# A change to a kernel

A Trainium2 kernel in raw Bass. Each change is traced through the code before it is run; then its result is given, and at the end why.

## The inputs

From the reference program:

~~~python
D_MODEL = 1024
BATCH = 1
SEQ = 256
DEPTH = 2
ATTN_HEADS = 8
HEAD_DIM = 64
ATTN_WIDTH = ATTN_HEADS * HEAD_DIM
CONV_GROUPS = 8
CONV_WIDTH = D_MODEL - ATTN_WIDTH
CONV_KERNEL = 31
MIX_IN = 3 * ATTN_WIDTH + 2 * CONV_WIDTH
ROPE_THETA = 10000.0
MOBA_BLOCK = 256
MOBA_TOPK = 3
MOBA_Q_CHUNK = 32
PEER_HEADS = 8
PEER_NKEYS = 128
PEER_EXPERTS = PEER_NKEYS * PEER_NKEYS
PEER_QDIM = 256
PEER_HALF = PEER_QDIM // 2
PEER_TOPK = 16
PEER_TOK_CHUNK = 128
DEEPNORM_ALPHA = (2 * DEPTH) ** 0.25
DEEPNORM_BETA = (8 * DEPTH) ** -0.25
LN_EPS = 1e-5
kernel_name = "hymba_moba_conformer_peer_deepnorm"
_drawn_inputs = setup_inputs
def setup_inputs(seed: int = 0) -> dict:
    key = jax.random.key(seed)
    ks = jax.random.split(key, 16)
    f32 = jnp.float32
    x = jax.random.normal(ks[0], (BATCH, SEQ, D_MODEL), f32)
    col_scale = jnp.concatenate([
        jnp.ones((2 * ATTN_WIDTH,), f32),
        jnp.full((ATTN_WIDTH,), DEEPNORM_BETA, f32),
        jnp.ones((2 * CONV_WIDTH,), f32)])
    w_in = jax.random.normal(ks[1], (DEPTH, D_MODEL, MIX_IN), f32) * D_MODEL ** -0.5 * col_scale
    conv_w = jax.random.normal(ks[2], (DEPTH, CONV_KERNEL, CONV_WIDTH), f32) * CONV_KERNEL ** -0.5
    conv_b = 0.01 * jax.random.normal(ks[3], (DEPTH, CONV_WIDTH), f32)
    conv_ln_g = 1.0 + 0.01 * jax.random.normal(ks[4], (DEPTH, CONV_WIDTH), f32)
    conv_ln_b = 0.01 * jax.random.normal(ks[5], (DEPTH, CONV_WIDTH), f32)
    w_out = jax.random.normal(ks[6], (DEPTH, D_MODEL, D_MODEL), f32) * D_MODEL ** -0.5 * DEEPNORM_BETA
    ln1_g = 1.0 + 0.01 * jax.random.normal(ks[7], (DEPTH, D_MODEL), f32)
    ln1_b = 0.01 * jax.random.normal(ks[8], (DEPTH, D_MODEL), f32)
    peer_wq = jax.random.normal(ks[9], (DEPTH, D_MODEL, PEER_HEADS * PEER_QDIM), f32) * D_MODEL ** -0.5
    peer_keys = jax.random.normal(ks[10], (DEPTH, PEER_HEADS, 2, PEER_NKEYS, PEER_HALF), f32) * PEER_HALF ** -0.5
    peer_u = jax.random.normal(ks[11], (DEPTH, PEER_EXPERTS, D_MODEL), f32) * D_MODEL ** -0.5
    peer_v = jax.random.normal(ks[12], (DEPTH, PEER_EXPERTS, D_MODEL), f32) * DEEPNORM_BETA
    ln2_g = 1.0 + 0.01 * jax.random.normal(ks[13], (DEPTH, D_MODEL), f32)
    ln2_b = 0.01 * jax.random.normal(ks[14], (DEPTH, D_MODEL), f32)
    return {"x": x, "w_in": w_in, "conv_w": conv_w, "conv_b": conv_b,
            "conv_ln_g": conv_ln_g, "conv_ln_b": conv_ln_b, "w_out": w_out,
            "ln1_g": ln1_g, "ln1_b": ln1_b, "peer_wq": peer_wq, "peer_keys": peer_keys,
            "peer_u": peer_u, "peer_v": peer_v, "ln2_g": ln2_g, "ln2_b": ln2_b}
def setup_inputs(seed=0):
    import zlib
    import numpy as np
    out = dict(_drawn_inputs(seed))
    spreads = {}
    factors = {'conv_b': 2.841, 'conv_ln_g': 3.419, 'conv_ln_b': 3.476}
    for name, (base, spread) in spreads.items():
        noise = np.random.default_rng([zlib.crc32(name.encode()), seed]).standard_normal(out[name].shape)
        drawn = base * np.exp(spread * noise) if base else spread * noise
        out[name] = __import__('jax').numpy.asarray(drawn.astype(out[name].dtype))
    for name, factor in factors.items():
        out[name] = (out[name] * factor).astype(out[name].dtype)
    return out
~~~

## The kernel

This version passes the check below. Parts that the changes do not touch are left out, as marked.

~~~python
from contextlib import ExitStack
import numpy as np
import concourse.bass as bass
from concourse import mybir
P = 128
SEQ, D, DEPTH = 256, 1024, 2
HEADS, DH = 8, 64
AW = HEADS * DH
CW = D - AW
TAPS = 31
PH, NK, TOPK = 8, 128, 16
HC = 2 * PH
ALPHA = (2 * DEPTH) ** 0.25
EPS = 1e-5
SCALE = DH ** -0.5
MASKED = -1e30
LOWEST = -3e38
TT = SEQ // P
KC = D // P
CT = CW // P
PAIRS = HEADS // 2
HALF = D // 2
AG0 = 0
QKV0 = AG0 + 2 * CT
WO0 = QKV0 + 3 * (KC // 2)
WQ0 = WO0 + KC
U0 = WQ0 + HC
V0 = U0 + NK
TILES = V0 + NK
# ... lines 30 to 36 stand in the diff
LEAST = 2.0 ** -100
EXPONENT = 0x7F800000
LN_REACH = float(D) ** 0.5
HI_LEAD, LO_LEAD = 3, 2
WHI_LEAD, WLO_LEAD = 2, 1
GROUP = 8
GROUPS = SEQ // GROUP
GROUP_TILES = NK // 2 // GROUPS
TURN_GROUPS = RING // GROUP_TILES
TABLE_BLOCKS = 6
SHIFTS, SHIFTED = 4, 3
STRIP = P // SHIFTS
WINDOW = 288
TAP_STEPS = (2, 8, 8)
assert SHIFTS * TAP_STEPS[-1] == TAPS + 1
PE_SHARE = SHIFTS * TAP_STEPS[0]
REACH = [SHIFTS * (steps - 1) + SEQ for steps in TAP_STEPS]
assert max(REACH) + SHIFTS - 1 <= WINDOW
PER_CHUNK = TAPS + 3
TOTALS = CW // STRIP
DVE_TAPS = ((0, 0, 4, 3, 4, 4, 4, 3), (4, 6, 4, 6, 2, 0, 6, 4))
# ... lines 58 to 61 left out
TOP_GROUPS = 4
# ... lines 63 to 102 left out
    def ended(self, turn, turns=1):
        assert turn.n == turn.per_turn, (turn.n, turn.per_turn)
        self.n += turns * turn.n
def build(nc, x_in, stream, keys_t, conv_p, ln_p, rope, causal, x1_dram, out):
    f32, f32r, u32, bf16, f16 = (mybir.dt.float32, mybir.dt.float32r, mybir.dt.uint32,
                                 mybir.dt.bfloat16, mybir.dt.float16)
    ALU, ACT = mybir.AluOpType, mybir.ActivationFunctionType
    X = mybir.AxisListType.X
    ds = bass.ds
    ctx = ExitStack()
    with ctx:
        start = (nc.sbuf_base + 31) // 32 * 32
        used = [start]
        def place(name, shape, dt=f32, at=None):
            size = int(np.prod(shape[1:])) * (2 if dt in (bf16, f16) else 4)
            if at is None:
                at = used[0]
                used[0] += size
            return nc.alloc_sbuf_tensor_at(name, shape, dt, offset=at)
        raw = place("raw", [P, RING, D])
# ... lines 123 to 129 stand in the diff
        def gate_tables(name, at):
            return (place("onehots" + name, [P, GROUP, 3 * SEG], f16, at=at + 3072),
                    place("gated" + name, [P, PARTS, GROUP, SEG], f16, at=at))
        tables_1 = gate_tables("_1", x_at)
        i_t = place("i_t", [P, SEQ, 3, 2], f16, at=x_at + 6144)
        used[0] = x_at + 6144 + SEQ * 3 * 2 * 2
        ident = place("ident", [P, P])
        iota = place("iota", [P, P])
        key_block = place("key_blocks", [P, 5, SEG], f16)
        gate_part = place("gate_part", [P, GROUPS, PARTS, GROUP, 2], f16)
        pad = used[0]
        sums_of = place("bound_sums", [P, P], bf16)
        bound = place("unit_bound", [P, UNIT_SLOTS])
        unit = place("unit_power", [P, UNIT_SLOTS])
        to_half = place("to_half", [P, UNIT_SLOTS])
        from_half = place("from_half", [P, UNIT_SLOTS])
        x_peak = place("x_peak", [P, 8])
        ident_h = place("ident_h", [P, P], f16)
        squares = place("unit_squares", [P, 2])
        assert used[0] <= pad + 1152
        used[0] = pad + 1152
# ... lines 151 to 157 stand in the diff
        small = place("small", [P, 160])
        act = used[0]
        h = place("h", [P, NK * SEQ])
        assert used[0] <= nc.sbuf_top, used[0]
        h_blocks = h[:, :].rearrange("p (b t) -> p b t", t=SEQ)
        gate_slots = ((tables_1, gate_tables("_2u", act + (NK - TABLE_BLOCKS) * SEQ * 4)),
                      (tables_1, gate_tables("_2v", act)))
        def inside(name, at, shape, dt=f32):
            assert at + int(np.prod(shape[1:])) * 4 <= NK * SEQ * 4
            return place(name, shape, dt, at=act + at)
        ln2_g, ln2_b = inside("ln2_g", 0, [P, D]), inside("ln2_b", 4096, [P, D])
        ln1_g, ln1_b = inside("ln1_g", 8192, [P, D]), inside("ln1_b", 12288, [P, D])
        rope_sb = inside("rope_sb", 16384, [P, TT, 2, DH])
        conv_sb = inside("conv_sb", 18944, [P, CT, TAPS + 3])
        u_pad = inside("u_pad", 19968, [P, CT, WINDOW])
        acc = inside("conv_acc", 24576, [P, CT, SEQ])
        xc = inside("conv_centred", 28672, [P, CT, SEQ])
        sq = inside("conv_squares", 32768, [P, CT, SEQ])
        sg = inside("sigmoid", 36864, [P, CT, SEQ])
        chunk_sums = inside("chunk_sums", 36864, [P, 2, SEQ])
        rstd = inside("conv_rstd", 40960, [P, 2, SEQ])
        q_sb = inside("q_rotated", 43008, [P, TT, AW])
        k_sb = inside("k_rotated", 47104, [P, TT, AW])
        m1, m2 = inside("rope_cos_part", 51200, [P, AW]), inside("rope_sin_part", 53248, [P, AW])
        v_sb = inside("v", 55296, [P, TT, AW])
        q_t = [inside(f"q_t_of_head{e}", at, [P, PAIRS, SEQ]) for e, at in enumerate((59392, 86016))]
        k_t = inside("k_t", 63488, [P, PAIRS, SEQ])
        four_taps = inside("four_taps_of_strips", 68608, [P, SHIFTS, SHIFTED * PER_CHUNK - SHIFTS])
        tri_f = inside("causal_f", 67584, [P, P])
        pr = inside("probs", 73728, [P, PROBS_RING, 3 * P])
        p_t = inside("probs_t", 79872, [P, PROBS_RING, 3 * P])
        shifted = [inside(f"shifted_u{n}", at, [P, SHIFTS, WINDOW])
                   for n, at in enumerate((73728, 86016, 90624))]
        spread = [inside(f"spread_taps{n}", at, [P, SHIFTS, TAP_STEPS[n], STRIP])
                  for n, at in enumerate((79872, 95232, 99328))]
        mixed = inside("mixed", 104320, [P, KC, 2, SEQ], f32r)
        res = inside("residual", 120832, [P, TT, D])
        early_raw = inside("early_raw", 36864, [P, EARLY, D])
# ... lines 196 to 201 stand in the diff
        top_iu = inside("top_index_u", t0 + 2048, [P, TT, HC, TOPK], u32)
        sg_rest = inside("topk_rest", t0 + 4096, [P, TT, TOP_GROUPS, NK])
        top_v = inside("top_values", t0 + 9216, [P, TT, HC, TOPK])
        top_i = inside("top_index", t0 + 11264, [P, TT, HC, TOPK])
        best_v = inside("best_values", t0 + 13312, [P, TT, PH, TOPK])
        best_c = inside("best_places", t0 + 14336, [P, TT, PH, TOPK], u32)
        gate = inside("gates", t0 + 15360, [P, TT, PH, TOPK])
        comb = inside("pair_sums", t0, [P, PAIR_HEADS * TT, SUMS])
        comb_rest = inside("pair_sums_rest", t0 + 4096, [P, PAIR_HEADS * TT, SUMS])
        matched = inside("matched_keys", 77824, [P, TOPK, TT * PH, 2, TOPK], f16)
        key_sums = inside("key_sums", 77824 + MATCH_SUMS * 1024, [P, MATCH_SUMS, 2, TT, PH * TOPK],
                          f16)
        def late(name, n, dt=f32):
            return inside(name, s_at + 1024 * n, [P, TT, PH, TOPK], dt)
        row_u, col_u = late("row_place", 2, u32), late("column_place", 3, u32)
        row_f, col_f, narrow_u, narrow_f = late("row_place_f", 4), late("column_place_f", 5), late("narrow_place", 6, u32), late("narrow_place_f", 7)
        is_narrow, place_f = late("is_narrow", 8), late("place_f", 9)
        places = inside("row_and_column", s_at, [P, TT * PH, 2, TOPK])
        gate_sum = inside("gate_sums", s_at + 10752, [P, TT, PH])
# ... lines 221 to 241 left out
        raw_in = [signal(f"raw_in{j}", (TILES - HALF_TILES) // RING, 16) for j in range(RING)]
        unit_in = [signal(f"unit_in{s}", 2 * len(range(s, UNITS - EARLY // 2, UNIT_SEMS)), 16)
                   for s in range(UNIT_SEMS)]
        early_in = [signal(f"early_raw_in{q}", 2, 16) for q in range(EARLY // 2)]
        squared, summed_ps = signal("unit_squared", UNITS), signal("unit_sum_ps", UNITS)
        bound_made = signal("unit_bound_made", UNITS)
        power_made, unit_made = signal("unit_power_made", UNITS), signal("unit_made", UNITS)
# ... lines 249 to 252 left out
        lo_done = [signal(f"lo_done{j}", TILES // RING) for j in range(RING)]
        tile_used = signal("tile_used", TILES, primed=RING)
# ... lines 255 to 288 left out
        four_taps_in = signal("four_taps_in", SHIFTS, 16)
        strips_summed = signal("strip_sums", SHIFTS - 1)
        spread_made, conv_ps = signal("spread_taps_made", SHIFTED), signal("conv_ps", SHIFTED)
        conv_out = signal("conv_ps_out", 2)
        qp_done, sp_ps = signal("peer_q_done", HC), signal("peer_scores_ps", TT * 4)
        s_done = signal("peer_scores_done", TT * 4)
        best_done, gate_exp = signal("best_done", 1), signal("gate_exp", 1)
        chosen, chosen_ps = signal("chosen", 1), signal("chosen_t_ps", TT)
        tables = signal("chosen_tables", TT)
        gelu_done = signal("gelu_done", NK, primed=RING)
        hot_done, gated_done = signal("onehots_done", 2 * GROUPS), signal("gated_done", 2 * GROUPS)
        blocks_made = signal("key_blocks_made", 5)
        g_ps, w_done = signal("gate_matrix_ps", 2 * GROUPS), signal("w_done", 2 * GROUPS, primed=2)
        whi_done, wlo_done = signal("w_hi_done", NK), signal("w_lo_done", NK)
        out_done = signal("out_done", 1, 16)
        act_held = ctx.enter_context(nc.semaphore("act_held"))
        pe_held = ctx.enter_context(nc.semaphore("pe_held"))
        dve_held = ctx.enter_context(nc.semaphore("dve_held"))
        pool_held = ctx.enter_context(nc.semaphore("pool_held"))
        dve_steps = ctx.enter_context(nc.semaphore("dve_steps"))
# ... lines 309 to 318 stand in the diff
            return early_in[q] if 2 * q < EARLY else unit_in[(q - EARLY // 2) % UNIT_SEMS]
        def unit_loaded(layer, q):
            before = 0 if 2 * q < EARLY else (q - EARLY // 2) // UNIT_SEMS
            return unit_loads(q)(layer, 2 * (before + 1))
        block = ctx.enter_context(nc.Block())
        @block.sync
        def _(sp):
            def load(turn, rows, j):
                sp.wait_ge(*lo_done[j](0, turn))
                sp.dma_start(raw[:, j, :], stream[ds((RING * rows + j) * P, P), :])\
                  .then_inc(*raw_in[j].one)
            sp.dma_start(raw[:, 0, :], stream[0:P, :]).then_inc(*raw_in[0].one)
            for t in range(TT):
                sp.dma_start(x[:, t, :], x_in[t * P:(t + 1) * P, :]).then_inc(*x_loaded[t].one)
            for j in range(1, RING):
                sp.dma_start(raw[:, j, :], stream[j * P:(j + 1) * P, :]).then_inc(*raw_in[j].one)
            turns = TILES // RING
            attn, conv = WO0 // RING, WO0 // RING + 1
            for layer in range(DEPTH):
                first = layer * turns
                if layer:
                    sp.wait_ge(*tile_used(layer - 1, TILES))
                sp.dma_start(conv_sb[:, :, :], conv_p[ds(layer * P, P), :]).then_inc(*conv_in.one)
                for s in range(SHIFTS):
                    column = (CT - SHIFTED) * PER_CHUNK + s
                    sp.dma_start(four_taps[s * STRIP:(s + 1) * STRIP, :, :],
                                 conv_p[ds(layer * P, P),
                                        column:column + SHIFTED * PER_CHUNK - SHIFTS]
                                 .rearrange("(b c) n -> c b n", c=STRIP))\
                      .then_inc(*four_taps_in.one)
                sp.dma_start(rope_sb[:, :, :, :], rope).then_inc(*rope_in.one)
                with sp.Fori(first + 1, first + attn) as turn:
                    for j in range(RING):
                        load(turn, turn, j)
                for turn, rows in ((attn, conv), (conv, attn)):
                    for j in range(RING):
                        load(first + turn, first + rows, j)
                for f in range(HALF_TILES):
                    n = WQ0 + f
# ... lines 358 to 368 stand in the diff
                    sp.dma_start(raw_of(f), stream[ds((layer * TILES + n) * P, P), :])\
                      .then_inc(*unit_loads(f // 2).one)
                with sp.Fori(first + V0 // RING, first + turns + (layer + 1 < DEPTH)) as turn:
                    for j in range(RING):
                        load(turn, turn, j)
            for t in range(TT):
                for c in range(2):
                    cols = slice(c * HALF, (c + 1) * HALF)
                    sp.wait_ge(*x_ready(DEPTH - 1, 2 * t + c + 1))
                    sp.dma_start(out[t * P:(t + 1) * P, cols], x[:, t, cols])\
                      .then_inc(*out_done.one)
            sp.wait_ge(*out_done(0, 2 * TT))
        @block.gpsimd
        def _(pool):
            nc.gpsimd.iota(iota[:, :], pattern=[[1, P]], base=0, channel_multiplier=0,
                           allow_small_or_imprecise_dtypes=True)
            nc.gpsimd.memset(ones[:, :], 1.0 / CW)
            nc.gpsimd.memset(tri_f[:, :], 0.0)
            nc.gpsimd.memset(ident[:, :], 0.0).then_inc(*pool_setup.one)
            pool.wait_ge(*pool_setup(0, 1))
# ... lines 389 to 404 left out
            for layer in range(DEPTH):
# ... lines 406 to 418 left out
                for q in range(UNITS):
                    slot = slice(q % UNIT_SLOTS, q % UNIT_SLOTS + 1)
# ... lines 421 to 439 left out
        def _(act):
            act.wait_ge(*consts_made(0, 1))
            for _ in range(RING):
                act.sem_inc(gelu_done.sem, 1)
            for layer in range(DEPTH):
                def head(turn, j):
                    turn, j = turn + j // RING, j % RING
                    after = 0 if turn < WQ0 // RING else HALF_TILES // RING
                    act.wait_ge(*raw_in[j](layer, turn - after + 1))
                    act.wait_ge(*tile_used(layer, RING * turn + (j - RING + 1)))
                    nc.scalar.activation(hi[:, j, :], raw[:, j, :], ACT.Copy).then_inc(*hi_done.one)
                def slot_of(f):
                    return slice(f // 2 % UNIT_SLOTS, f // 2 % UNIT_SLOTS + 1)
                def half_head(f):
                    n = WQ0 + f
                    act.wait_ge(*unit_made(layer, f // 2 + 1))
                    act.wait_ge(*tile_used(layer, n - RING + 1))
                    nc.scalar.activation(half_w[:, n % RING, 0, :], raw_of(f), ACT.Copy,
                                         scale=to_half[:, slot_of(f)]).then_inc(*hi_done.one)
                def square(q):
# ... lines 460 to 466 stand in the diff
                    if f < HALF_TILES:
                        half_head(f)
                    else:
                        head(0, WQ0 + f)
                def x_head(layer, done, t, c):
                    act.wait_ge(*xt_ps(layer, done + 2 * t + c + 1))
                    src = ring_banks[2 * t + c][:, :].rearrange("p (k t) -> p k t", k=4)
                    here = slice(4 * c, 4 * c + 4), 0, slice(t * P, (t + 1) * P)
                    if done:
                        act.wait_ge(*x_unit(layer, 4))
                        nc.scalar.activation(xt_half[:, here[0], here[1], here[2]], src, ACT.Copy,
                                             scale=x_peak[:, 5:6]).then_inc(*xt_hi.one)
                    else:
                        nc.scalar.activation(xt[:, here[0], here[1], here[2]], src, ACT.Copy)\
                          .then_inc(*xt_hi.one)
                def root(which, t):
                    act.wait_ge(*ln_meaned(layer, TT * which + t + 1))
                    nc.scalar.activation(ln_spare[:, :], res[:, t, :], ACT.Square,
                                         bias=ln_mean[:, t:t + 1],
# ... lines 486 to 488 left out
                    nc.scalar.activation(ln_std[:, t:t + 1], ln_squares[:, t:t + 1], ACT.Sqrt,
                                         scale=1.0 / D, bias=eps[:, :]).then_inc(*ln_root.one)
# ... lines 491 to 526 left out
                for n in range(AG0, QKV0):
                    head(0, n + HI_LEAD)
                    c = (n - AG0) // 2
                    if (n - AG0) % 2:
                        act.wait_ge(*tile_used(layer, n + 1))
# ... lines 532 to 564 left out
                head(0, WO0 - 1)
                act.dma_start(ln1_g[:, :], ln_p[ds(layer * 4, 1), :].to_broadcast([P, D]))\
                   .then_inc(*ln1_in.one)
                act.dma_start(ln1_b[:, :], ln_p[ds(layer * 4 + 1, 1), :].to_broadcast([P, D]))\
# ... lines 569 to 588 left out
                nc.scalar.activation(sq[:, :, :], xc[:, :, :], ACT.Square)\
                  .then_inc(*sq_done.one)
                sums_from_ps(1)
                head(0, WO0)
# ... lines 593 to 612 left out
                act.wait_ge(*tile_used(layer, WO0))
# ... lines 614 to 618 left out
                head(0, WO0 + 1)
                for g in range(HEADS):
# ... lines 621 to 625 left out
                    if g < 2:
                        head(0, WO0 + 2 + g)
                    if g >= 2 and g % 2 == 0:
                        pv_heads(g // 2 - 1)
                        head(0, WO0 + PAIRS + g // 2 - 1)
                act.dma_start(keys_sb[:, :, :], keys_t[ds(layer * P, P), :]).then_inc(*keys_in.one)
                square(0)
                pv_heads(PAIRS - 1)
                head(0, WQ0 - 1)
                square(1)
                nc.scalar.preload_act_table(ACT.Sqrt)
                root(0, 0)
                half_head(0)
                half_head(1)
                x_head(layer, 4, 0, 0)
                root(0, 1)
                x_head(layer, 4, 0, 1)
                x_head(layer, 4, 1, 0)
                x_head(layer, 4, 1, 1)
                half_head(2)
                square(2)
                def score_group(c):
                    for t in range(TT):
                        act.wait_ge(*sp_ps(layer, TT * c + t + 1))
                        at = (t * HC + c * TOP_GROUPS) * NK
                        nc.scalar.activation(s_sb[:, at:at + TOP_GROUPS * NK],
                                             ring_banks[(TT * c + t) % 4][:, :], ACT.Copy)\
                          .then_inc(*s_done.one)
                for n in range(WQ0, U0):
                    half_head(n - WQ0 + HI_LEAD)
                    act.wait_ge(*tile_used(layer, n + 1))
# ... lines 657 to 666 stand in the diff
                            act.dma_start(x1_dram[t * P:(t + 1) * P, :], x[:, t, :])\
                               .then_inc(*x1_kept.one)
                    if n > WQ0 and (n - WQ0) % TOP_GROUPS == 0:
                        score_group((n - WQ0) // TOP_GROUPS - 1)
                nc.scalar.preload_act_table(ACT.Gelu)
                def u_turn(i, before_last=None, after_first=None):
                    for j in range(RING):
                        b = RING * i + j
                        f = U0 - WQ0 + b
                        next_head(f + HI_LEAD)
                        if after_first and j == 1:
                            after_first()
                        if before_last and j == RING - 1:
                            before_last()
                        act.wait_ge(*tile_used(layer, U0 + b + 1))
# ... lines 682 to 689 stand in the diff
                act.wait_ge(*best_done(layer, 1))
                nc.scalar.activation(gate[:, :, :, :], gate[:, :, :, :], ACT.Exp)\
                  .then_inc(*gate_exp.one)
                nc.scalar.preload_act_table(ACT.Gelu)
                for i in range(EXP_TURN, G_TURN):
                    u_turn(i)
                act.wait_ge(*tables(layer, TT))
                for i in range(G_TURN, LAST):
                    u_turn(i)
                def w_head(i, j):
                    i, j = i + j // RING, j % RING
                    act.wait_ge(*tile_used(layer, RING * i + (V0 + j - RING + 1)))
                    nc.scalar.activation(ws[:, j, 0, :], h[:, ds(i * (RING * SEQ) + j * SEQ, SEQ)],
                                         ACT.Copy).then_inc(*whi_done.one)
                def first_w_heads():
                    act.wait_ge(*w_done(layer, GROUPS))
                    act.wait_ge(*squared(layer, UNITS))
                    for b in range(WHI_LEAD):
                        nc.scalar.activation(ws[:, b, 0, :], h[:, b * SEQ:(b + 1) * SEQ],
# ... lines 709 to 726 left out
                act.dma_start(ln2_g[:, :], ln_p[ds(layer * 4 + 2, 1), :].to_broadcast([P, D]))\
                   .then_inc(*ln2_in.one)
                act.dma_start(ln2_b[:, :], ln_p[ds(layer * 4 + 3, 1), :].to_broadcast([P, D]))\
# ... lines 730 to 744 left out
        def _(dve):
# ... lines 746 to 760 left out
            vec.tensor_copy(ident_h[:, :], ident[:, :]).then_inc(*masks_made.one)
            vec.tensor_copy(tri[:, :], tri_f[:, :]).then_inc(*masks_made.one)
            for layer in range(DEPTH):
                step = Steps(dve, dve_steps, layer * DVE_STEPS, DVE_STEPS)
                def rest(turn, j):
                    turn, j = turn + j // RING, j % RING
                    dve.wait_ge(*hi_done(layer, RING * turn + (j + 1)))
                    vec.tensor_tensor(lo[:, j, :], raw[:, j, :], hi[:, j, :].bitcast(f32),
                                      ALU.subtract).then_inc(*lo_done[j].one)
                def bound_of(q):
                    dve.wait_ge(*summed_ps(layer, q + 1))
                    src = unit_bank(q)
                    slot = slice(q % UNIT_SLOTS, q % UNIT_SLOTS + 1)
                    vec.tensor_scalar(bound[:, slot].bitcast(u32), src.bitcast(u32), 1, EXPONENT,
                                      ALU.logical_shift_right, ALU.bitwise_and)\
                       .then_inc(*bound_made.one)
                def half_rest(f):
                    n, slot = WQ0 + f, f // 2 % UNIT_SLOTS
                    dve.wait_ge(*hi_done(layer, n + 1))
                    here = half_w[:, n % RING]
# ... lines 781 to 788 stand in the diff
                    else:
                        rest(0, n)
                def x_rests(done):
                    for t, c in ((0, 0), (0, 1), (1, 0), (1, 1)):
                        dve.wait_ge(*xt_hi(layer, done + 2 * t + c + 1))
                        src = ring_banks[2 * t + c][:, :].rearrange("p (k t) -> p k t", k=4)
                        if done:
                            here = xt_half[:, 4 * c:4 * c + 4, :, t * P:(t + 1) * P]
                            vec.scalar_tensor_tensor(here[:, :, 1, :], src, x_peak[:, 5:6],
                                                     here[:, :, 0, :], ALU.mult, ALU.subtract)\
                               .then_inc(*xt_lo.one)
                        else:
                            here = xt[:, 4 * c:4 * c + 4, :, t * P:(t + 1) * P]
                            vec.tensor_tensor(here[:, :, 1, :], src, here[:, :, 0, :].bitcast(f32),
                                              ALU.subtract).then_inc(*xt_lo.one)
                def layer_norm(which, gain, shift, last):
                    halves = [slice(c * HALF, (c + 1) * HALF) for c in range(2)]
                    def summed(t, c):
                        cols = halves[c]
                        step(vec.scalar_tensor_tensor(
# ... lines 809 to 811 left out
                    def centred_gain(t):
                        step.settle()
                        vec.tensor_scalar(ln_mean[:, t:t + 1], ln_sum[:, 2 * t:2 * t + 1],
                                          ln_sum[:, 2 * t + 1:2 * t + 2], -1.0 / D,
# ... lines 816 to 836 left out
                    dve.wait_ge(*tile_used(layer, (WQ0, TILES)[which]))
# ... lines 838 to 870 left out
                def rotate(banks, dst, before, tokens=range(TT)):
                    for t in tokens:
                        if before + t:
                            dve.wait_ge(*rotated(layer, before + t))
# ... lines 875 to 889 left out
                def spread_taps():
# ... lines 891 to 896 left out
                    for n, count in enumerate(TAP_STEPS):
                        first = n * PER_CHUNK
                        taps_of = slice(first, first + SHIFTS * (count - 1) + 1, SHIFTS)
# ... lines 900 to 922 left out
                for m, count in enumerate(DVE_TAPS[1]):
                    rest(0, QKV0 + m + LO_LEAD)
                    taps(count, 2)
                    if m == 5:
                        dve.wait_ge(*rope_in(layer, 1))
                        dve.wait_ge(*tile_used(layer, QKV0 + 4))
# ... lines 929 to 963 left out
                rest(0, WO0 - 2)
                dve.wait_ge(*tile_used(layer, QKV0 + KC))
# ... lines 966 to 971 left out
                rest(0, WO0 - 1)
# ... lines 973 to 982 left out
                rest(0, WO0)
# ... lines 984 to 987 left out
                for g in range(HEADS):
# ... lines 989 to 996 left out
                    if g < 3:
                        rest(0, WO0 + 1 + g)
                    elif g % 2:
                        rest(0, WO0 + PAIRS + g // 2 - 1)
# ... lines 1001 to 1007 left out
                rest(0, WQ0 - 1)
# ... lines 1009 to 1011 left out
                bound_of(0)
                layer_norm(0, ln1_g, ln1_b, x1_ready)
                bound_of(1)
                x_rests(4)
                half_rest(0)
                made = [WQ0 + 1]
# ... lines 1018 to 1050 left out
                for i in range(PH // PAIR_HEADS):
                    for e in range(PAIR_HEADS):
                        g0 = 2 * (PAIR_HEADS * i + e)
                        sums = comb[:, TT * e:TT * e + TT, :]
                        for cols, a0, n_a, n_b in ((slice(0, WIDE_SUMS), 0, WIDE, TOPK),
                                                   (slice(WIDE_SUMS, SUMS), WIDE, TOPK - WIDE,
                                                    NARROW)):
                            first = top_v[:, :, g0, a0:a0 + n_a]
                            second = top_v[:, :, g0 + 1, 0:n_b]
                            shape = [P, TT, n_a, n_b]
                            step(vec.tensor_tensor(
                                sums[:, :, cols].rearrange("p t (a b) -> p t a b", b=n_b),
                                first[:, :, :, None].to_broadcast(shape),
# ... lines 1064 to 1148 left out
                chosen_at = U0 + RING * CHOSEN_TURN
                assert made[0] <= chosen_at + LO_LEAD, made[0] - U0
# ... lines 1151 to 1173 left out
                def u_rest(i, j):
                    any_rest(U0 + RING * i + j + LO_LEAD)
# ... lines 1176 to 1264 left out
        def _(pe):
            mm = nc.tensor.matmul
            for _ in range(RING):
                pe.sem_inc(tile_used.sem, 1)
# ... lines 1269 to 1271 left out
            for layer in range(DEPTH):
# ... lines 1273 to 1288 left out
                def unit_sum(first, turn=0):
                    pe.wait_ge(*squared(layer, 2 * turn + (first + 1)))
                    if first > 2:
                        pe.wait_ge(*bound_made(layer, 2 * turn + first))
                    upper = squares[:, first % 2:first % 2 + 1].bitcast(bf16)[:, 1:2]
                    mm(unit_bank(first), sums_of[:, :], upper, start=True, stop=True)\
                      .then_inc(*summed_ps.one)
                def tile_by_x(slot, dst, weight=weight, xt=xt):
# ... lines 1297 to 1301 left out
                    last.then_inc(*tile_used.one)
                def half_tile(slot, dst):
                    tile_by_x(slot, dst, half_weight, xt_half)
                def first_by_x(n0, dsts, done, ready, clock_products, weight=weight, xt=xt,
# ... lines 1306 to 1327 left out
                    for n, dst in tiles:
                        pe.wait_ge(*lo_done[n % RING](layer, n // RING + 1))
# ... lines 1330 to 1332 left out
                        last.then_inc(*tile_used.one)
                def tokens_by_tile(t, slot, stationary, chunks, banks, first, final):
                    for n, (k, col, c) in enumerate(chunks):
                        dst, cols = banks[c][:, :], slice(col, col + HALF)
                        begin = first and n < len(banks)
# ... lines 1338 to 1343 left out
                def by_tile(slot, stationary, chunks, banks, first, final):
                    for t in range(TT):
                        last = tokens_by_tile(t, slot, stationary, chunks, banks[t], first, final)
                    last.then_inc(*tile_used.one)
                def last_tiles(wait, stationary):
# ... lines 1349 to 1357 left out
                    for c in range(2):
                        for j in range(RING):
                            last = piece_of(1, j, halves[c:c + 1])
                            if c == 1:
                                last.then_inc(*tile_used.one)
                            elif j == RING - 1:
# ... lines 1364 to 1384 left out
                for n in range(AG0 + early, QKV0):
                    pe.wait_ge(*lo_done[n % RING](layer, n // RING + 1))
# ... lines 1387 to 1397 left out
                def qkv_half(n, t):
                    g, m = (n - QKV0) // 4, (n - QKV0) % 4
                    if t == 0:
                        pe.wait_ge(*lo_done[n % RING](layer, n // RING + 1))
# ... lines 1402 to 1404 left out
                    if t == TT - 1:
                        last.then_inc(*tile_used.one)
# ... lines 1407 to 1462 left out
                def conv_project(c, t):
                    n = WO0 + c
                    pe.wait_ge(*mix_conv(layer, c + 1))
                    pe.wait_ge(*lo_done[n % RING](layer, n // RING + 1))
# ... lines 1467 to 1469 left out
                    if t == TT - 1:
                        last.then_inc(*tile_used.one)
# ... lines 1472 to 1474 left out
                qkv_half(WO0 - 4, 0)
                total_of_chunks(0, mean_ps)
                qkv_half(WO0 - 4, 1)
                qkv_half(WO0 - 3, 0)
                pe.wait_ge(*sq_done(layer, 1))
                sums_of_chunks(1, sq)
                qkv_half(WO0 - 3, 1)
# ... lines 1482 to 1484 left out
                qkv_tile(WO0 - 2)
# ... lines 1486 to 1488 left out
                qkv_tile(WO0 - 1)
# ... lines 1490 to 1499 left out
                def attention_ready(c):
                    n = WO0 + CT + c
# ... lines 1502 to 1504 left out
                    if c == RING - 1:
                        unit_sum(0)
                    pe.wait_ge(*lo_done[n % RING](layer, n // RING + 1))
# ... lines 1508 to 1510 left out
                    pe.wait_ge(*keys_in(layer, 1))
                    for t in range(TT):
                        if c >= 2:
                            pe.wait_ge(*s_done(layer, TT * (c - 2) + t + 1))
                        for k in range(TOP_GROUPS):
                            g = TOP_GROUPS * c + k
                            last = mm(ring_banks[(TT * c + t) % 4][:, k * NK:(k + 1) * NK],
                                      qp_t[:, g, t * P:(t + 1) * P], keys_sb[:, g, :],
                                      start=True, stop=True)
                        last.then_inc(*sp_ps.one)
                pe.wait_ge(*bound_made(layer, 1))
                first_by_x(WQ0, [acc_banks[e][:, 0:SEQ] for e in range(2)], 4,
                           lambda t, c: x1_ready(layer, 2 * t + c + 1), AT_NORM, half_weight,
                           xt_half, lambda: unit_sum(1))
                unit_sum(2)
                for n in range(WQ0 + 2, U0):
                    pe.wait_ge(*lo_done[n % RING](layer, n // RING + 1))
                    if n == WQ0 + 2:
                        pe.wait_ge(*bound_made(layer, 2))
# ... lines 1530 to 1539 stand in the diff
                    pe.wait_ge(*lo_done[j](layer, i + (U0 // RING + 1)))
                def u_tile(i, j, sums=2):
# ... lines 1542 to 1549 stand in the diff
                    pe.wait_ge(*w_done(layer, seg * GROUPS + TURN_GROUPS * i + (k - 1)))
                    for t in range(GROUP):
                        dst = (acc_banks, ring_banks)[seg][k % 2][:, t * SEG:(t + 1) * SEG]
                        for part in range(PARTS):
                            last = mm(dst, one_hot[:, t, SEG:], gated_a[:, part, t, :],
                                      start=part == 0, stop=part == PARTS - 1)
                    last.then_inc(*g_ps.one)
                for j in range(RING):
                    pe.wait_ge(*s_done(layer, TT * (SCORE_GROUPS - 2) + j + 1))
                    u_tile(0, j)
                    if j == 0:
                        key_scores(SCORE_GROUPS - 1)
                with pe.Fori(1, CHOSEN_TURN) as i:
                    for j in range(RING):
                        u_tile(i, j)
                pe.wait_ge(*chosen(layer, 1))
                for t in range(TT):
                    for c in range(2):
                        for a in range(MATCH_SUMS):
                            mm(bank[t][:, c * P:(c + 1) * P], key_sums[:, a, c, t, :],
# ... lines 1570 to 1576 left out
                def gates_beside(i, sums):
                    for j in range(RING):
# ... lines 1579 to 1581 left out
                        u_tile(i + G_TURN, j, sums)
# ... lines 1583 to 1591 left out
                def v_turn(i, first=False, gates=1):
                    for j in range(RING):
# ... lines 1594 to 1597 left out
                        by_tile(j, v_part(j), [(0, 0, 0), (0, HALF, 1)], model_banks,
                                first and j == 0, False)
                def v_ready(i, j):
                    pe.wait_ge(*lo_done[j](layer, i + (V0 // RING + 1)))
                    pe.wait_ge(*wlo_done(layer, RING * i + (j + 1)))
                pe.wait_ge(*gelu_done(layer, NK - 2))
                v_turn(0, first=True, gates=1)
# ... lines 1605 to 1619 left out
def kernel(x, w_in, conv_w, conv_b, conv_ln_g, conv_ln_b, w_out, ln1_g, ln1_b,
# ... lines 1621 to 1629 left out
    stream = np.concatenate([ag.reshape(L, -1, D), qkv.reshape(L, -1, D), w_out,
                             wq.reshape(L, -1, D), u.reshape(L, -1, D),
                             peer_v.reshape(L, -1, D)], axis=1).reshape(-1, D)
# ... lines 1633 to 1636 left out
    ln_p = np.stack([np.asarray(a) for a in (ln1_g, ln1_b, ln2_g, ln2_b)], 1).reshape(L * 4, D)
    arrays = {
        "x": np.asarray(x).reshape(SEQ, D), "stream": stream, "keys_t": keys_t, "conv_p": conv_p,
# ... lines 1640 to 1645 left out
    result = nc.dram_tensor("result", (SEQ, D), mybir.dt.float32, kind="ExternalOutput").ap()
    x1_dram = nc.dram_tensor("x1_kept", (SEQ, D), mybir.dt.float32, kind="Internal").ap()
    build(nc, *args, x1_dram, result)
    r = run_bass_kernel_spmd(nc, [{f"in_{name}": a for name, a in arrays.items()}], core_ids=[0])
    return np.asarray(r.results[0]["result"]).reshape(1, SEQ, D)
~~~

## The check

Each version is built for the chip and then run in the instruction-level simulator with its race detector on. The run must end, and the outputs must be finite and agree with the reference within bounds. A version can fail by a data race, a semaphore race, a deadlock, NaN or inf, wrong values, a read of memory that it has not written, or a refusal by the build. The simulator fills memory that was never written with NaN and refuses most reads of bytes that still belong to an earlier tile.

## Change 1, to the kernel above

~~~diff
--- before.py
+++ after.py
@@ -30,7 +30,7 @@
 RING = 4
 HALF_TILES = U0 + NK - WQ0
 UNITS = HALF_TILES // 2
-RAW_RING, UNIT_SLOTS, UNIT_SEMS = 8, 8, 4
+RAW_RING, UNIT_SLOTS, UNIT_SEMS = 10, 8, 5
 EARLY = 4
 QP_BANKS = 3
 BOUND_UNIT = 2.0 ** -26
@@ -123,7 +123,7 @@
         hi = place("hi", [P, RING, D], f32r)
         lo_at = used[0]
         lo = place("lo", [P, RING, D], f32r)
-        raw_8 = place("raw_8", [P, RAW_RING, D], at=start)
+        raw_8 = place("raw_8", [P, 2 * RING, D], at=start)
         half_w = place("half_tiles", [P, RING, 2, D], f16, at=lo_at)
         x_at = used[0]
         x = place("x", [P, TT, D])
@@ -151,7 +151,7 @@
         xt_at = used[0]
         xt = place("xt", [P, KC, 2, SEQ], f32r)
         xt_half = place("xt_half", [P, KC, 2, SEQ], f16, at=xt_at + KC * SEQ * 4)
-        unread = place("squares_unread", [P, 2, D], bf16, at=xt_at)
+        raw_more = place("raw_more", [P, RAW_RING - 2 * RING, D], at=xt_at)
         ws = place("w_split", [P, RING, 2, SEQ], f32r, at=xt_at)
         ones = place("ones", [P, P])
         ident_b, tri = place("ident_b", [P, P], bf16), place("causal", [P, P], bf16)
@@ -196,6 +196,8 @@
         ln_spare = inside("ln_squares_unused", 86016, [P, D])
         qp_t = inside("peer_q_t", 19968, [P, HC, SEQ])
         keys_sb = inside("keys_sb", 67584, [P, HC, NK])
+        unread = [place("squares_unread", [P, 2, D], bf16, at=at)
+                  for at in (act + 94208, act + 118 * SEQ * 4, xt_at)]
         s_at = (NK * 3 // 4) * SEQ * 4
         s_sb = inside("scores", s_at, [P, TT * HC * NK])
         t0 = s_at + TT * HC * NK * 4
@@ -309,10 +311,15 @@
         def whole_number(column):
             return column.bitcast(mybir.dt.int32)
         def raw_of(f):
-            return early_raw[:, f, :] if f < EARLY else raw_8[:, (f - EARLY) % RAW_RING, :]
+            if f < EARLY:
+                return early_raw[:, f, :]
+            slot = (f - EARLY) % RAW_RING
+            return raw_more[:, slot, :] if slot < 2 else raw_8[:, slot - 2, :]
         def raw_unit(q):
-            first = 2 * q if 2 * q < EARLY else (2 * q - EARLY) % RAW_RING
-            return (early_raw if 2 * q < EARLY else raw_8)[:, first:first + 2, :]
+            if 2 * q < EARLY:
+                return early_raw[:, 2 * q:2 * q + 2, :]
+            slot = (2 * q - EARLY) % RAW_RING
+            return raw_more[:, :, :] if slot < 2 else raw_8[:, slot - 2:slot, :]
         def unit_bank(q):
             return bank[5 if q == 0 else 2 if q == 1 else 3][:, SEQ + q % 2:SEQ + q % 2 + 1]
         def unit_loads(q):
@@ -358,11 +365,13 @@
                     if f == 0:
                         sp.wait_ge(*normed(layer, CT))
                         sp.wait_ge(*qk_ps(layer, 4))
-                    elif EARLY <= f < EARLY + RING:
-                        before = n - 2 * RING
+                    elif f == EARLY:
+                        sp.wait_ge(*tile_used(layer, WO0))
+                    elif EARLY + 2 <= f < EARLY + 2 + RING:
+                        before = n - RAW_RING
                         sp.wait_ge(*lo_done[before % RING](layer, before // RING + 1))
-                    elif EARLY + RING <= f < EARLY + RAW_RING:
-                        sp.wait_ge(*tile_used(layer, n - 3 * RING + 1))
+                    elif EARLY + 2 + RING <= f < EARLY + RAW_RING:
+                        sp.wait_ge(*tile_used(layer, n - RAW_RING - RING + 1))
                     elif f >= EARLY + RAW_RING:
                         before = n - RAW_RING
                         sp.wait_ge(*lo_done[before % RING](layer, before // RING + 1))
@@ -460,7 +469,11 @@
                     if q:
                         act.wait_ge(*squared(layer, q))
                     act.wait_ge(*unit_loaded(layer, q))
-                    nc.scalar.activation(unread[:, :, :], raw_unit(q), ACT.Square,
+                    if q == UNITS - 1:
+                        gone = WQ0 + HALF_TILES - RAW_RING + 1
+                        act.wait_ge(*lo_done[gone % RING](layer, gone // RING + 1))
+                    nc.scalar.activation(unread[0 if q < 45 else 1 if q < UNITS - 1 else 2]
+                                         [:, :, :], raw_unit(q), ACT.Square,
                                          accum_out=squares[:, q % 2:q % 2 + 1])\
                       .then_inc(*squared.one)
                 def next_head(f):
@@ -657,10 +670,10 @@
                     nc.scalar.activation(qp_t[:, n - WQ0, :], acc_banks[(n - WQ0) % QP_BANKS][:, 0:SEQ],
                                          ACT.Copy, scale=from_half[:, slot_of(n - WQ0)])\
                       .then_inc(*qp_done.one)
-                    if n == WQ0:
-                        square(3)
-                    if n % 2:
-                        square((n - WQ0 + 7) // 2)
+                    if n <= WQ0 + 1:
+                        square(n - WQ0 + 3)
+                    elif n % 2 == 0:
+                        square((n - WQ0 + 8) // 2)
                     if n == WQ0 + KEEP_X:
                         act.wait_ge(*x1_ready(layer, 2 * TT))
                         for t in range(TT):
@@ -682,8 +695,8 @@
                         nc.scalar.activation(h[:, b * SEQ:(b + 1) * SEQ], ring_banks[j][:, 0:SEQ],
                                              ACT.Gelu, scale=from_half[:, slot_of(f)])\
                           .then_inc(*gelu_done.one)
-                        if f % 2 and (f + 7) // 2 < UNITS:
-                            square((f + 7) // 2)
+                        if f % 2 == 0 and (f + 8) // 2 < UNITS:
+                            square((f + 8) // 2)
                 u_turn(0, after_first=lambda: score_group(SCORE_GROUPS - 1))
                 for i in range(1, EXP_TURN):
                     u_turn(i)
@@ -781,8 +794,8 @@
                     vec.scalar_tensor_tensor(here[:, 1, :], raw_of(f), to_half[:, slot:slot + 1],
                                              here[:, 0, :], ALU.mult, ALU.subtract)\
                        .then_inc(*lo_done[n % RING].one)
-                    if f % 2 == 0 and 2 <= f // 2 + 1 < UNITS:
-                        bound_of(f // 2 + 1)
+                    if f % 2 and (f + 3) // 2 < UNITS:
+                        bound_of((f + 3) // 2)
                 def any_rest(n):
                     if WQ0 <= n < V0:
                         half_rest(n - WQ0)
@@ -1530,10 +1543,10 @@
                     if n >= WQ0 + QP_BANKS:
                         pe.wait_ge(*qp_done(layer, n - WQ0 - QP_BANKS + 1))
                     half_tile(n % RING, acc_banks[(n - WQ0) % QP_BANKS][:, 0:SEQ])
-                    if n == WQ0 + 2:
-                        unit_sum(3)
-                    if n % 2:
-                        unit_sum(max(4, (n - WQ0 + 5) // 2))
+                    if n <= WQ0 + 3:
+                        unit_sum(n - WQ0 + 1)
+                    elif n % 2 == 0:
+                        unit_sum((n - WQ0 + 6) // 2)
                     if n > WQ0 and (n - WQ0) % TOP_GROUPS == 0:
                         key_scores((n - WQ0) // TOP_GROUPS - 1)
                 def u_ready(i, j):
@@ -1542,8 +1555,8 @@
                     u_ready(i, j)
                     pe.wait_ge(*gelu_done(layer, RING * i + (j - RING + 1)))
                     half_tile(j, ring_banks[j][:, 0:SEQ])
-                    if j % 2 and j // 2 < sums:
-                        unit_sum((U0 - WQ0 + j + 5) // 2, i)
+                    if j % 2 == 0 and j // 2 < sums:
+                        unit_sum((U0 - WQ0 + j + 6) // 2, i)
                 def gate_matrices(seg, i, k, slot=0):
                     one_hot, gated_a = gate_slots[seg][slot]
                     pe.wait_ge(*gated_done(layer, seg * GROUPS + TURN_GROUPS * i + (k + 1)))
~~~

### Trace

1. The diff, hunk by hunk.
 - `RAW_RING` 8→10, `UNIT_SEMS` 4→5.
 - `raw_8` keeps 8 slots; `raw_more` gives 2 slots at `xt_at`.
 - `unread` leaves `xt_at` for three places: act+94208, act+120832, `xt_at`.
 - `raw_of` and `raw_unit` index the ten slots.
 - SP waits from f=4 on change.
 - `square` gets a wait for the last unit and a choice of `unread`.
 - ACT's squares move: `square(3)`, `square(4)` at n=28, 29, then even n.
 - The u turns square at even f.
 - DVE's `bound_of` moves to odd f.
 - PE's `unit_sum` moves: n=30, 31, then even n; even j in `u_tile`.

2. Constants: WO0=20, WQ0=28, U0=44, V0=172, TILES=300, HALF_TILES=144, UNITS=72. Units loaded through `unit_in` number 70, 14 per semaphore, 28 increments of 16 each. Unit q uses semaphore and slot pair (q-2)%5. Its next loads wait for `lo_done` of the tile ten back, which follows the square that waited for the earlier loads. No increment can serve the wrong wait.

3. Are the first loads safe?
 - f=4, 5 go to `raw_more`, 8192 bytes, the lower half of `xt`. `tile_used(layer, WO0)` closes all AG and QKV tiles. `xt_half` starts at +8192, just past it.
 - f=6 to 9 go to `raw[0..3]`; f=6 has n=34, before=24, `lo_done[0]` at 7. Tile 24 was in `raw[0]`, so this matches.
 - f=10 is `raw_8[4]`=`hi[0]`; `tile_used` at 38-14+1=25 covers tile 24. f=13 waits for 28, tile 27.
 - f=14 reuses f=4's slot and waits for tile 32's `lo_done`.

4. The far end. f=134, 135 are the last in `raw_more`; f=136 to 139 are in `raw`, f=140 to 143 in `hi`. V tile 172 loads into `raw[0]` after `lo_done[0]` reaches 43 (tile 168, f=140), and DVE is strict FIFO, so f=136 is finished. `head` of tile 172 waits for `tile_used` 169, so f=140 in `hi[0]` is consumed.
 `square(71)` is at f=134 and writes `xt_at`. gone=28+144-10+1=163, f=135, whose `half_head` was issued at f=132. `ws` overlays `raw_more`, and `first_w_heads` waits for `squared` 72, which follows that wait. The order holds.

5. `unread[0]` covers act+94208 to 98304. `matched` ends at 94208 and `s_sb` begins at 98304; `shifted[2]` and `spread[1]` overlap, but ACT reaches `square(0)` after `tile_used(layer, WO0)` and the attention loop, past the convolution's matmuls. Blocks 92 to 95 of `h` are written only from f=108, and q=44 is squared at f=80.
 `unread[1]` covers 120832 to 124928, over part of `sg_rest`, part of `top_v` and the first half of `res`. Its first use is q=45 at f=82, turn 16. Seg 0 has 32 gate groups, two a turn, so G_TURN would be at most 16, and ACT waits for `tables` before it. The last use, q=70 at f=132, precedes block 118 at f=134; `_2u` starts at 124928. These constants' own lines are left out, but nothing printed contradicts the placing.

6. Are all units counted once? ACT: 0, 1, 2, then 3, 4 at n=28, 29; 5 to 11 at n=30 to 42; 12 to 71 at f=16 to 134. PE: 0, 1, 2; 3, 4 at n=30, 31; 5 to 10 at n=32 to 42; 11+2i and 12+2i in turns. DVE: 2 at f=1 up to 71 at f=139. The sequences agree.

7. Could the earlier waits deadlock? PE at n=32 needs `squared` 6 (ACT n=30) and `bound_made` 5 (DVE f=5). f=5 needs `half_head(5)` from ACT n=30, which waits only for `unit_made` 3 and `tile_used` 30. That runs. `key_scores(0)` now follows a need for DVE's f=5; the DVE lines that interleave rests with score waits are left out. For `key_scores(3)` the new need is f=17, while ACT's `half_head(20)` before `score_group(3)` formerly needed f=18, so that one eases.

8. `squares` has only two columns, written by `accum_out=squares[:, q % 2:q % 2 + 1]` and read on PE as `squares[:, first % 2:...]`. `square(q)` waits for `squared(layer, q)`, which is ACT's own count, and for its loads. It never waits for `summed_ps`. What keeps it behind `unit_sum(q-2)`?
 - q=4, column 0, ACT n=29: `half_head(4)` waits for `unit_made` 3, which needs `bound_of(2)`, which needs `unit_sum(2)`. Ordered.
 - q=5, column 1, ACT n=30: (2+8)//2=5. Its reader to outlive is `unit_sum(3)`, at PE n=30.
 - q=6, ACT n=32: `tile_used` 33 comes after PE's `unit_sum(4)` at n=31. Ordered.
 - q=7, ACT n=34: `tile_used` 35 follows `unit_sum(5)` at n=32. A steady q has tile 2q-8 used after `unit_sum(q-2)` at 2q-10. Ordered.

9. Follow q=5. PE at n=30 issues `half_tile(...)`, whose last matmul does `last.then_inc(*tile_used.one)`, making 31. Only then comes `unit_sum(3)`, which waits for `squared` 4 and `bound_made` 3 and then reads column 1.
 ACT at n=30 does `half_head(5)` (`unit_made` 3, `tile_used` 30), then `act.wait_ge(*tile_used(layer, n + 1))`, value 31, then the copy into `qp_t`, then `square(5)`. The wait of 31 is met by the matmul in front of `unit_sum(3)`.

10. Does another wait of `square(5)` close it? `squared` 5 is ACT's own. `unit_loaded(5)` covers f=10, 11, whose SP waits are `tile_used` 25 and 26 behind `lo_done` of tiles 24 to 27. `unit_made` 4, which would imply `unit_sum(3)`, is first awaited by `half_head(6)` at n=31, after the square. No chain leads from `unit_sum(3)` to `square(5)`. Formerly `square(5)` stood at n=31, where `tile_used` 32 follows `unit_sum(3)`; the shift by one tile removed that order. The Trainium skill's architecture overview says engines run in parallel and only semaphores order them.

11. Bank check. For q of 2 and above the unit bank is 3, and from q=3 on `unit_sum` waits for the previous bound, so PE's sum and DVE's read alternate. The remaining bank lists are left out; nothing printed points to a new clash.

12. Weighing. The buffer moves hold. The unseen DVE interleaving leaves a small deadlock risk. The certain fault is ACT's write of `squares[:, 1:2]` in `square(5)` with no order against PE's read in `unit_sum(3)`, first in layer 0. Even if timing gives the right value, that pair is unordered for a race detector. The forecast is a data race.

Verdict before the run: it fails with a data race (chance of passing: 7 in 100).

### Result

The version failed with a data race.

~~~text
RaceCondition: Single-core race (core 0)
WRITE(unit_squares_69) without proper synchronization with prior op READ(unit_squares_69) which is PE instruction #778, but this WRITE is only synchronized with PE instructions through #777.
Prior Instruction I-8885 :  PE Matmult wait:S[unit_bound_made]>=3 out=[dt.float32@bank3_set+257:[[512, 128], [1, 1]]] in=[dt.bfloat16@unit_squares_69_set+3:[[4, 128], [1, 1]], dt.bfloat16@bound_sums_62_set:[[128, 128], [1, 128]]] start_tensor_calc=True stop_tensor_calc=True tile_size=(128, 128) tile_position=(0, 0)  update:S[unit_sum_ps]++1
Current Instruction I-2107 : ACT Activation wait:S[unit_in3]>=32 out=[dt.bfloat16@squares_unread_120_set:[[2048, 128], [1, 2048]], dt.float32@unit_squares_69_set+1:[[2, 128], [1, 1]]] in=[dt.float32@raw_8_52_set+4096:[[8192, 128], [1, 2048]], 0, 1, 0] func=ActivationFunctionType.Square  update:S[unit_squared]++1
~~~

## Trying a fix

Steps 8 to 10 found this fault. The write is `square(5)`, column 1 of `squares`, waiting for `unit_in3` at 32; the read is `unit_sum(3)`, PE #778, one past #777. While `squares` has only two columns, a repair must put `unit_sum(q-2)` before `square(q)`; a wait in `square` does so for every unit.

~~~diff
--- before.py
+++ after.py
@@ -469,4 +469,6 @@
                     if q:
                         act.wait_ge(*squared(layer, q))
+                    if q >= 2:
+                        act.wait_ge(*summed_ps(layer, q - 1))
                     act.wait_ge(*unit_loaded(layer, q))
                     if q == UNITS - 1:
~~~

`summed_ps` at q-1 means that `unit_sum(q-2)` has finished reading the column that `square(q)` overwrites. PE alone raises it, in order, and no count changes. For q=5 the sum needs `squared` 4 and `bound_made` 3, neither of which depends on `square(5)`; elsewhere the order already existed. The remaining risk is a deadlock at PE n=32, where `unit_sum(5)` needs DVE's f=5 before `key_scores(0)`, or an overlap in left-out lines. A pass is likely. Chance of passing: 77 in 100.

The patched version failed with a data race.

~~~text
RaceCondition: Single-core race (core 0)
WRITE(h_78) without proper synchronization with prior op WRITE(squares_unread_121) which is Activation instruction #463, but this WRITE is only synchronized with Activation instructions through #459.
Prior Instruction I-3045 : ACT Activation wait:S[unit_in3]>=448 out=[dt.bfloat16@squares_unread_121_set:[[2048, 128], [1, 2048]], dt.float32@unit_squares_69_set:[[2, 128], [1, 1]]] in=[dt.float32@raw_8_52_set+4096:[[8192, 128], [1, 2048]], 0, 1, 0] func=ActivationFunctionType.Square  update:S[unit_squared]++1
Current Instruction I-3055 : ACT Activation wait:S[tile_used]>=167 out=[dt.float32@h_78_set+30208:[[32768, 128], [1, 256]]] in=[dt.float32@bank6_set:[[512, 128], [1, 256]], 0, dt.float32@from_half_66_set+3:[[8, 128], [1, 1]], 0] func=ActivationFunctionType.Gelu  update:S[gelu_done]++1
~~~

### A second try, on top of the first

The first fault is gone: the run reaches the far end, where a second fault that it hid now shows. The prior write is `square(70)`: `unit_in3` at 448 is 28 times 16, the last load, and 121 is `unread[1]`. The current write is the Gelu into `h` at 30208, which is 118 times 256, block 118. That is where `unread[1]`, at `act + 118 * SEQ * 4`, starts. ACT issues `square(70)` at f=132 and block 118 at f=134. Step 5 took this program order for completion, but the Gelu is synchronized only through ACT #459, short of #463. Every other square in `unread[0]` or `unread[1]` is awaited by its successor; `square(71)` comes only after this Gelu. A repair is a wait for `squared` at `UNITS - 1` before block 118. Blocks 119 to 121 follow that wait.

~~~diff
--- before.py
+++ after.py
@@ -694,4 +694,6 @@
                         if before_last and j == RING - 1:
                             before_last()
+                        if b == 118:
+                            act.wait_ge(*squared(layer, UNITS - 1))
                         act.wait_ge(*tile_used(layer, U0 + b + 1))
                         nc.scalar.activation(h[:, b * SEQ:(b + 1) * SEQ], ring_banks[j][:, 0:SEQ],
~~~

The 71st increment of `squared` belongs to `square(70)`, so its write to `unread[1]` has ended before any of blocks 118 to 121 is written. ACT issued that square earlier, so the wait cannot deadlock, and no count changes. `unread[0]` is safe by later squares' waits, and `unread[2]` by `first_w_heads` waiting for `squared` 72. What remains is the V hand-over on `raw_more` and `ws`, and layer 1, neither of which a run has yet reached. A pass is likely. Chance of passing: 80 in 100.

The patched version passed the check.

The pass confirms both waits together in the simulator; no run tested the second alone, and the patched version was not run on a chip. The patch cures both missing orders. For units other than 5 the wait on `summed_ps` repeats order that existed. The ten slots and moved calls stay. The pass also covers the V hand-over and layer 1.

## Why change 1 failed

The rule that decides the first fault is in the Trainium skill's architecture overview: engines run in parallel and only semaphores order them. Before the change `square(5)` stood at n=31, where `tile_used` 32 comes after `unit_sum(3)`.

A chip has the same hazard: a late PE read could take unit 5's sum for unit 3's bound. No run shows whether timing would hide it.

The second fault has another rule, shown by the second message: issue order on one engine does not by itself count as completion of the earlier write. On ACT, a later write to the same bytes needs a wait, direct or through a chain, or an explicit drain, that covers the earlier write. No run shows whether a chip would meet this second fault. Before the change `unread` lay at `xt_at`, outside `h`, so no Gelu block wrote over a square's output. The wait on `squared` before a following square orders squares among themselves, and covers a Gelu only if it stands before that Gelu.

The trace in hindsight. The forecast of a data race was right. Steps 8 to 10 decided it: two columns, reader `unit_sum(3)`, writer `square(5)`, and `tile_used` 31 raised one instruction before the read.

Step 5 closed the end of the second `unread` place by ACT program order, and the run after the first patch showed that this order was not enough between `square(70)` and block 118 of `h`. Step 12's statement that the buffer moves hold fell short by that pair. Step 5 also took `G_TURN` from unprinted constants, step 7 left the DVE interleaving open, and step 11 rested on omitted bank lists.

The patched version keeps those placements and the moved calls, and the simulator found no deadlock in it. Step 12's deadlock doubt is settled for the simulator only.

To carry over. When a change moves a writer or a reader of a reused buffer, check each slot's previous reader against its next writer, at the first and last trips as well as the steady ones. A semaphore raised by the instruction just before that reader does not cover it. When a scratch output moves over a live buffer, look for a wait, direct or through a chain, between its last write and the next write there, even on one engine.
